# A change to a kernel

A Trainium2 kernel in raw Bass. Each change is traced through the code before it is run; then its result is given, and at the end why.

## The inputs

From the reference program:

~~~python
D_MODEL = 2048
BATCH = 1
SEQ = 512
DEPTH = 1
DEC_BATCH = 8
DEC_SEQ = 8
PAST_LEN = 4096
PAGE_SIZE = 128
N_META = 16
MIX_W = D_MODEL
RET_HEADS = 4
RET_DK = (MIX_W // 2) // RET_HEADS
RET_DV = (MIX_W // 2) // RET_HEADS
RET_CHUNK = 128
RET_THETA = 10000.0
SWA_HD = 64
SWA_HEADS = (MIX_W // 2) // SWA_HD
SWA_KV_HEADS = 2
SWA_GROUP = SWA_HEADS // SWA_KV_HEADS
WINDOW = 128
BUF_LEN = min(WINDOW, PAST_LEN)
ROPE_THETA = 500000.0
ROT_DIM = SWA_HD // 4
FFN_HIDDEN = -(-8 * D_MODEL // (3 * 256)) * 256
ALPHA = (2.0 * DEPTH) ** 0.25
BETA = (8.0 * DEPTH) ** -0.25
LN_EPS = 1e-5
NEG_INF = -1e30
PROJ_SIZES = (RET_HEADS * RET_DK, RET_HEADS * RET_DK, RET_HEADS * RET_DV, RET_HEADS * RET_DV,
              SWA_HEADS * SWA_HD, SWA_KV_HEADS * SWA_HD, SWA_KV_HEADS * SWA_HD)
PROJ_W = sum(PROJ_SIZES)
kernel_name = "hymba_retention_swa_sink_deepnorm_step"
_drawn_inputs = setup_inputs
def setup_inputs(seed: int = 0) -> dict:
    key = jax.random.key(seed)
    ks = jax.random.split(key, 20)
    f32 = jnp.float32
    nrm = lambda k, shape, s: jax.random.normal(k, shape, f32) * s
    return {
        "x_prompt": nrm(ks[0], (BATCH, SEQ, D_MODEL), 1.0),
        "x_sample": nrm(ks[1], (DEC_BATCH, DEC_SEQ, D_MODEL), 1.0),
        "state_ret": nrm(ks[2], (DEPTH, DEC_BATCH, RET_HEADS, RET_DK, RET_DV), 0.5),
        "cache_swa_k": nrm(ks[3], (DEPTH, DEC_BATCH, BUF_LEN, SWA_KV_HEADS, SWA_HD), 1.0),
        "cache_swa_v": nrm(ks[4], (DEPTH, DEC_BATCH, BUF_LEN, SWA_KV_HEADS, SWA_HD), 1.0),
        "meta_tokens": nrm(ks[5], (N_META, D_MODEL), 1.0),
        "ln_emb_g": 1.0 + nrm(ks[6], (D_MODEL,), 0.02),
        "ln_emb_b": nrm(ks[7], (D_MODEL,), 0.02),
        "w_in": nrm(ks[8], (DEPTH, D_MODEL, PROJ_W), D_MODEL ** -0.5),
        "w_out": nrm(ks[9], (DEPTH, MIX_W, D_MODEL), BETA * MIX_W ** -0.5),
        "swa_sinks": nrm(ks[10], (DEPTH, SWA_HEADS), 0.5),
        "ln_mix_g": 1.0 + nrm(ks[11], (DEPTH, D_MODEL), 0.02),
        "ln_mix_b": nrm(ks[12], (DEPTH, D_MODEL), 0.02),
        "w_ffn_gate": nrm(ks[13], (DEPTH, D_MODEL, FFN_HIDDEN), D_MODEL ** -0.5),
        "w_ffn_up": nrm(ks[14], (DEPTH, D_MODEL, FFN_HIDDEN), D_MODEL ** -0.5),
        "w_ffn_down": nrm(ks[15], (DEPTH, FFN_HIDDEN, D_MODEL), BETA * FFN_HIDDEN ** -0.5),
        "ln_ffn_g": 1.0 + nrm(ks[16], (DEPTH, D_MODEL), 0.02),
        "ln_ffn_b": nrm(ks[17], (DEPTH, D_MODEL), 0.02),
    }
def setup_inputs(seed=0):
    import zlib
    import numpy as np
    out = dict(_drawn_inputs(seed))
    spreads = {}
    factors = {'swa_sinks': 8.0,
     'ln_mix_g': 2.794,
     'ln_mix_b': 2.792,
     'ln_ffn_g': 2.906,
     'ln_ffn_b': 2.826}
    for name, (base, spread) in spreads.items():
        noise = np.random.default_rng([zlib.crc32(name.encode()), seed]).standard_normal(out[name].shape)
        drawn = base * np.exp(spread * noise) if base else spread * noise
        out[name] = __import__('jax').numpy.asarray(drawn.astype(out[name].dtype))
    for name, factor in factors.items():
        out[name] = (out[name] * factor).astype(out[name].dtype)
    return out
~~~

## The kernel

This version passes the check below. Parts that the changes do not touch are left out, as marked.

~~~python
from contextlib import ExitStack, contextmanager
import numpy as np
import concourse.bass as bass
from concourse import mybir
F32 = mybir.dt.float32
F32R = mybir.dt.float32r
ALU = mybir.AluOpType
ACT = mybir.ActivationFunctionType
AX_X = mybir.AxisListType.X
P = 128
D = 2048
SEQ, N_META = 512, 16
DEC_B, DEC_T = 8, 8
PAST = 4096
HEADS, DK = 4, 256
# ... lines 16 to 21 left out
T = TP + TS
NT = T // 2
KT = D // P
KP = 4
SLOTS = 4
# ... lines 27 to 30 left out
RET_BLOCKS = 8
# ... lines 32 to 43 left out
def shape_constants():
# ... lines 45 to 52 left out
    swa_rot = np.zeros((P, 2, T), f)
    swa_rot[:, 0] = 1.0
    swap = np.zeros((P, P), f)
    for b in (0, HD):
        for i in range(half):
            swa_rot[b + i, 0] = swa_rot[b + half + i, 0] = np.cos(sang[i])
            swa_rot[b + i, 1] = -np.sin(sang[i])
            swa_rot[b + half + i, 1] = np.sin(sang[i])
# ... lines 61 to 66 left out
    gam = 1.0 - 2.0 ** (-5.0 - np.arange(HEADS, dtype=np.float64))
    hc = np.zeros((HEADS, P, HC_W + HS_W), np.float64)
# ... lines 69 to 72 left out
    for h in range(HEADS):
# ... lines 74 to 97 left out
    return {
        "c_ret_rot": ret_rot, "c_swa_rot": swa_rot, "c_perm": perm, "c_head": hc.astype(f),
        "c_mask_p": mask_p, "c_mask_c": mask_c, "c_mask_n": mask_n, "c_ident": np.eye(P, dtype=f),
    }
class Count:
    def __init__(self, eng, sem):
        self.eng, self.sem, self.base, self.n = eng, sem, 0, 0
    def link(self, ins, met=None):
        self.n += 1
        ins.then_inc(self.sem, 1)
        value = self.base + self.n
        if met is not None and not isinstance(value, int):
            value = self.eng.to_reg(value)
            self.eng.wait_ge(met, 1)
        self.eng.wait_ge(self.sem, value)
# ... lines 113 to 119 left out
def hymba_step_kernel(nc, I, O):
    with ExitStack() as ctx:
# ... lines 122 to 144 left out
        PIECE = KP * P * 4
        raw = at("raw", [P, SLOTS, KP, P], R4)
        wh = at("wh", [P, SLOTS, KP, P], R4 + SLOTS * PIECE, F32R)
        wl = at("wl", [P, SLOTS, KP, P], R4 + 2 * SLOTS * PIECE, F32R)
        keep = Area(R4 + 3 * SLOTS * PIECE, END)
# ... lines 150 to 183 left out
        swa_rot = sa("swa_rot", [P, 2, T])
# ... lines 185 to 193 left out
        z_raw = sa("z_raw", [P, T])
        z_tmp = sa("z_tmp", [P, T])
        z_rot = sa("z_rot", [P, T])
# ... lines 197 to 221 left out
        fu = ta("fu", [P, T])
        G = ctx.enter_context(nc.psum_tensor("G", [P, 2, 2, 512], F32))
        A = ctx.enter_context(nc.psum_tensor("A", [P, 4, 512], F32))
        def gt(par):
            return G[:, par, :, 0:NT]
        def halves(ap):
            return ap.rearrange("p (h t) -> p h t", h=2)
        def f32(ap):
            return ap.bitcast(F32)
        def sem(name):
            return ctx.enter_context(nc.semaphore(name))
        def in_col(what, i, n=1):
            return slice(100 + 5 * i + what, 100 + 5 * i + what + n)
        ST6, MV, VE, SD, RS = slice(0, 24), slice(24, 26), slice(26, 27), slice(27, 28), slice(28, 29)
        raw_in = [sem(f"raw_in{i}") for i in range(SLOTS)]
        s_hi, s_lo, s_pe = sem("s_hi"), sem("s_lo"), sem("s_pe")
        g_free = [sem(f"g_free{i}") for i in range(2)]
        dve_c, act_c, pool_c = sem("dve_c"), sem("act_c"), sem("pool_c")
        s_const, s_vecT, s_vec = sem("s_const"), sem("s_vecT"), sem("s_vec")
        x_in = [sem(f"x_in{i}") for i in range(len(IN_TILES))]
        s_ve0, s_sd0, s_xn, s_xtr, s_xf, s_xh, s_xl = (sem(n) for n in ("s_ve0", "s_sd0", "s_xn", "s_xtr", "s_xf", "s_xh", "s_xl"))
        s_rot_in, s_hc, s_st_in, s_st_out = sem("s_rot_in"), sem("s_hc"), sem("s_st_in"), sem("s_st_out")
        s_kq, s_ropev, s_ropep, s_kvT, s_kv, s_sc, s_mask = (sem(n) for n in ("s_kq", "s_ropev", "s_ropep", "s_kvT", "s_kv", "s_sc", "s_mask"))
# ... lines 245 to 251 stand in the diff
        c_k = [sem(f"c_k{i}") for i in range(CACHE_SLOTS)]
        s_cm, s_kT, s_kTe, s_cl, s_clx, s_cneg, s_cexp, s_cpn, s_ctr, s_cpt, s_cpv, s_os, s_osm, s_omh, s_oml = (
            sem(n) for n in ("s_cm", "s_kT", "s_kTe", "s_cl", "s_clx", "s_cneg", "s_cexp", "s_cpn", "s_ctr", "s_cpt", "s_cpv", "s_os", "s_osm", "s_omh", "s_oml"))
        s_kv_out = sem("s_kv_out")
        s_ones, s_yr, s_acc, s_mu, s_mean, s_dif, s_sq, s_accq, s_var, s_vs, s_sdl, s_rstd, s_nrm, s_h32, s_hh, s_hl, s_yba = (
            sem(n) for n in ("s_ones", "s_yr", "s_acc", "s_mu", "s_mean", "s_dif", "s_sq", "s_accq", "s_var", "s_vs", "s_sdl", "s_rstd", "s_nrm", "s_h32", "s_hh", "s_hl", "s_yba"))
        s_sg, s_fu, s_fh, s_fl, s_add, s_otr, s_ote, s_gb, s_vo, s_so, s_no, s_go, s_bo, s_dout = (
            sem(n) for n in ("s_sg", "s_fu", "s_fh", "s_fl", "s_add", "s_otr", "s_ote", "s_gb", "s_vo", "s_so", "s_no", "s_go", "s_bo", "s_dout"))
        B_SWA = RET_BLOCKS * HEADS
        B_OUT = B_SWA + 10
        B_FFN = B_OUT + KT
        GU, DN = 2 * KP, KT // KP
        B_LOOP = B_FFN + GU
        LOOPS = (GROUPS - 1) // 2
        B_LAST = B_LOOP + LOOPS * 2 * (GU + DN)
        U_IN = KT // 2
        U_OUT = U_IN + B_OUT // 2
        U_OUT2 = U_OUT + KT // 2
        U_FFN = U_OUT2 + KT // 2
        U_LOOP = U_FFN + KP
        U_LAST = U_LOOP + LOOPS * 2 * (KP + KT // 2)
        w_in, w_out = I["w_in"][0], I["w_out"][0]
        w_gate, w_up, w_down = I["w_ffn_gate"][0], I["w_ffn_up"][0], I["w_ffn_down"][0]
# ... lines 275 to 280 left out
        def wait_apart(eng, s, count, met=s_vec, n=1):
            if isinstance(count, int):
                eng.wait_ge(s, count)
                return
            count = eng.to_reg(count)
            eng.wait_ge(met, n)
            eng.wait_ge(s, count)
        block = ctx.enter_context(nc.Block())
        @block.sync
        def _(sp_):
            def pieces(b, src, col):
                for q in range(SLOTS):
                    wait_apart(sp_, s_lo, b * 4 + (q + 1), s_lo, 4)
                    sp_.dma_start(raw[:, q], src[q * 512:(q + 1) * 512, bass.ds(col, P)].rearrange(
                        "(k p) n -> p k n", p=P)).then_inc(raw_in[q], 16)
            def down(b, g, rb):
                for q in range(SLOTS):
                    sp_.wait_ge(s_lo, b * 4 + (q + 1))
                    sp_.dma_start(raw[:, q], w_down[bass.ds(g * 512, 512), bass.ds(rb * 512 + q * P, P)].rearrange(
                        "(k p) n -> p k n", p=P)).then_inc(raw_in[q], 16)
            def out_pieces(b, i, half):
                for q in range(SLOTS):
                    wait_apart(sp_, s_lo, b * 4 + (q + 1), s_lo, 4)
                    r0 = half * (D // 2) + q % 2 * 512
                    sp_.dma_start(raw[:, q], w_out[r0:r0 + 512, bass.ds(i * 256 + q // 2 * P, P)].rearrange(
# ... lines 306 to 313 left out
            with sp_.Fori(0, HEADS) as h:
                for z, col in enumerate(ret_cols(h)):
                    pieces(h * RET_BLOCKS + z, w_in, col)
            pieces(B_SWA, w_in, SK_COL)
            pieces(B_SWA + 1, w_in, SV_COL)
            with sp_.Fori(0, 8) as j:
                pieces(j + (B_SWA + 2), w_in, j * P + SQ_COL)
            for half in range(2):
                with sp_.Fori(0, KT // 2) as i:
                    out_pieces(i + (B_OUT + half * (KT // 2)), i, half)
            for p in range(2 * SLOTS):
                sp_.wait_ge(s_lo, B_FFN * 4 + (p + 1))
                sp_.dma_start(raw[:, p % SLOTS], (w_gate, w_up)[p % 2][p // 2 * 512:(p // 2 + 1) * 512, 0:P].rearrange(
                    "(k p) n -> p k n", p=P)).then_inc(raw_in[p % SLOTS], 16)
# ... lines 328 to 336 left out
        def _(pe):
            def piece(b, q, par, use, hi, lo, first=False, ks=(0, KP)):
                if ks[0] == 0:
                    pe.wait_ge(s_lo, b * 4 + (q + 5))
                    if q == 0:
                        pe.wait_ge(g_free[par], use)
                if first:
                    pe.wait_ge(s_xl, 4 * q + 4)
                for k in range(*ks):
                    kk = KP * q + k
                    for w, x, one in ((wh, hi, kk == 0), (wh, lo, False), (wl, hi, False)):
                        for n in range(2):
                            mm = pe.matmul(G[:, par, n, 0:NT], w[:, q, k, :], x[:, kk, n * NT:(n + 1) * NT],
                                           start=one, stop=(kk == KT - 1 and w is wl))
                if ks[1] == KP:
                    mm.then_inc(s_pe, 1)
            def tile(b, par, use, hi, lo, **kw):
                for q in range(SLOTS):
                    piece(b, q, par, use, hi, lo, **kw)
            def down(b, gs, use, then=None):
                for q in range(SLOTS):
                    pe.wait_ge(s_lo, b * 4 + (q + 5))
                    pe.wait_ge(g_free[q % 2], use + q // 2)
                    for k in range(KP):
                        for w, x, one in ((wh, fh, k == 0), (wh, fl, False), (wl, fh, False)):
                            for n in range(2):
                                mm = pe.matmul(G[:, q % 2, n, 0:NT], w[:, q, k, :], x[:, gs, k, n * NT:(n + 1) * NT],
                                               start=one, stop=(k == KP - 1 and w is wl))
# ... lines 365 to 367 left out
            def out_piece(b, q, use, half, ks=(0, KP)):
                if ks[0] == 0:
                    pe.wait_ge(s_lo, b * 4 + (q + 5))
                    if q % 2 == 0:
                        pe.wait_ge(g_free[q // 2], use)
                for k in range(*ks):
                    kk = half * (KT // 2) + q % 2 * KP + k
                    for w, x, one in ((wh, mh, q % 2 == 0 and k == 0), (wh, ml, False), (wl, mh, False)):
                        for n in range(2):
                            mm = pe.matmul(G[:, q // 2, n, 0:NT], w[:, q, k, :], x[:, kk, n * NT:(n + 1) * NT],
                                           start=one, stop=(q % 2 == 1 and k == KP - 1 and w is wl))
# ... lines 379 to 382 left out
            for k in range(KT):
                if k >= 2:
                    pe.wait_ge(g_free[k % 2], k // 2)
# ... lines 386 to 482 left out
            def values_keys_queries(h, last=None):
                for z in range(6):
                    for q in range(SLOTS):
                        piece(h * RET_BLOCKS + z, q, z % 2, h * 4 + (U_IN + z // 2), xh, xl, first=(last is None and z == 0))
                        if last is not None:
                            sample_step(last, 4 * z + q)
            def prompt(h):
                for t in range(8):
                    z = 6 + t // 4
                    piece(h * RET_BLOCKS + z, t % 4, z % 2, h * 4 + (U_IN + 3), xh, xl)
# ... lines 493 to 500 left out
            with pe.Fori(0, HEADS - 1) as i:
                values_keys_queries(i + 1, i)
                prompt(i + 1)
            for i in range(SAMPLE_STEPS):
                b = B_SWA + i // 4
                piece(b, i % 4, b % 2, U_IN + b // 2, xh, xl)
                sample_step(HEADS - 1, i)
            def swap(src, bank):
                for n in range(2):
                    mm = pe.matmul(A[:, bank + n, 0:NT], perm[:, src, :], (z_raw if src == 0 else z_rot)[:, n * NT:(n + 1) * NT],
                                   start=True, stop=True)
                return mm
            piece(B_SWA + 3, 0, 1, U_IN + B_SWA // 2 + 1, xh, xl)
            pe.wait_ge(s_swc, 16 * 4)
            pe.wait_ge(g_free[0], U_IN + B_SWA // 2 + 1)
            pe.wait_ge(s_ret, HEADS)
            swap(0, 0).then_inc(s_ev, 1)
            piece(B_SWA + 3, 1, 1, 0, xh, xl)
            pe.wait_ge(g_free[1], U_IN + B_SWA // 2 + 1)
# ... lines 520 to 522 left out
            tr.then_inc(s_ev, 1)
            piece(B_SWA + 3, 2, 1, 0, xh, xl)
            pe.wait_ge(s_rot, 1)
            swap(1, 0).then_inc(s_ev, 1)
            pe.wait_ge(s_evd, 1)
            pe.transpose(A[:, 2, 0:P], z_rot[:, TP - P:TP], ident[:, :])
            pe.transpose(A[0:TS, 2, P:2 * P], z_rot[:, TP:T], ident[:, :]).then_inc(s_ev, 1)
            piece(B_SWA + 3, 3, 1, 0, xh, xl)
            pe.wait_ge(s_evd, 2)
            swap(2, 0).then_inc(s_ev, 1)
            def logits(j, n):
# ... lines 534 to 539 left out
                for i in range(2):
                    mm = pe.matmul(A[0:w, 2 + i, c0:c0 + k1 - k0],
                                   z_rot[i * HD:(i + 1) * HD, t0:t0 + w], k2[i * HD:(i + 1) * HD, kv, k0:k1],
                                   start=True, stop=True)
                mm.then_inc(s_l, 1)
# ... lines 545 to 568 left out
            def ret_out_piece(p, ks=(0, KP)):
                out_piece(B_OUT + p // 4, p % 4, U_OUT + p // 4, 0, ks)
            for j in range(8):
                def half_piece(i):
                    ks = (0, KP // 2) if i % 2 == 0 else (KP // 2, KP)
                    if j < 6:
                        piece(B_SWA + 4 + j, i // 2, j % 2, U_IN + (B_SWA + 4 + j) // 2, xh, xl, ks=ks)
# ... lines 576 to 581 left out
                pe.wait_ge(g_free[j % 2], U_IN + (B_SWA + 2 + j) // 2 + 1)
# ... lines 583 to 624 left out
            def cache_logits(b):
                pe.wait_ge(s_kTe, b + 1)
                if b == 0:
                    pe.wait_ge(s_qs, 16 * 16)
# ... lines 629 to 667 left out
            def column_sums(x, bank=0):
                for n in range(2):
                    mm = pe.matmul(A[:, bank + n, 0:NT], ones[:, :], x[:, n * NT:(n + 1) * NT], start=True, stop=True)
                return mm
            pe.wait_ge(s_oml, 1)
            for q in range(SLOTS):
                out_piece(B_OUT + KT // 2, q, U_OUT2, 1)
# ... lines 675 to 677 left out
            with pe.Fori(1, KT // 2) as i:
                for q in range(SLOTS):
                    out_piece(i + (B_OUT + KT // 2), q, i + U_OUT2, 1)
# ... lines 681 to 693 left out
            for p in range(2 * SLOTS):
                pe.wait_ge(s_lo, B_FFN * 4 + (p + 5))
                if p < 2:
                    pe.wait_ge(g_free[p], U_FFN)
                pe.wait_ge(s_hl, KP * (p // 2) + KP)
                for k in range(KP):
                    kk = KP * (p // 2) + k
                    for w, x, one in ((wh, hh, kk == 0), (wh, hl, False), (wl, hh, False)):
                        for n in range(2):
                            mm = pe.matmul(G[:, p % 2, n, 0:NT], w[:, p % SLOTS, k, :], x[:, kk, n * NT:(n + 1) * NT],
                                           start=one, stop=(kk == KT - 1 and w is wl))
# ... lines 705 to 714 left out
            def turn_out(rb_, tts=range(len(TT))):
                for par in range(2):
                    pe.wait_ge(g_free[par], U_LAST + 2 * rb_ + 2)
# ... lines 718 to 730 left out
        def _(act):
            c = Count(act, act_c)
            def hi(b, q, free=True):
# ... lines 734 to 736 left out
                act.copy(wh[:, q], raw[:, q]).then_inc(s_hi, 1)
# ... lines 738 to 744 left out
            for i, n in enumerate(IN_TILES):
                act.wait_ge(s_ve0, i + 1)
                act.activation(small[0:n, in_col(3, i)], small[0:n, in_col(2, i)], ACT.Sqrt).then_inc(s_sd0, 1)
                act.wait_ge(s_xm, i + 1)
                act.activation(xin[0:n, i, :], xin[0:n, i, :], ACT.Identity, bias=small[0:n, in_col(4, i)],
                               scale=small[0:n, in_col(3, i)]).then_inc(s_xn, 1)
            for q in range(SLOTS):
# ... lines 752 to 754 left out
            for k in range(KT):
                act.wait_ge(g_free[k % 2], k // 2 + 1)
                act.copy(xh[:, k, :], xf[:, k % XF_SLOTS, :]).then_inc(s_xh, 1)
            def copy_tile(b, par, dst):
                act.wait_ge(s_pe, b * 4 + 4)
                return act.copy(halves(dst), gt(par))
# ... lines 761 to 785 left out
            def values_keys_queries(h, last=None):
                for z in range(6):
                    b = h * RET_BLOCKS + z
                    for q in range(SLOTS):
                        if q == 3:
# ... lines 791 to 794 left out
                            copy_tile(b, z % 2, dst).then_inc(g_free[z % 2], 1)
# ... lines 796 to 798 left out
            def prompt(h):
                act.wait_ge(s_hc, h * 16 + 16)
                for t in range(8):
                    b = h * RET_BLOCKS + 6 + t // 4
                    hi(b + 1, t % 4)
                    if t % 4 == 3:
                        act.wait_ge(s_pe, b * 4 + 4)
                        act.activation(halves(gate[:, t // 4, :]), gt(t // 4), ACT.Silu).then_inc(g_free[t // 4], 1)
# ... lines 807 to 812 left out
            with act.Fori(0, HEADS - 1) as i:
                values_keys_queries(i + 1, i)
                prompt(i + 1)
            for i in range(SAMPLE_STEPS):
                b = B_SWA + i // 4
                if i in (3, 7):
                    copy_tile(b, b % 2, (z_raw if i == 3 else sv_raw)[:, :]).then_inc(g_free[b % 2], 1)
                hi(b + 1, i % 4)
                sample_step(HEADS - 1, i)
            sample_step(HEADS - 1, SAMPLE_STEPS)
            b = B_SWA + 3
            hi(b + 1, 0)
            hi(b + 1, 1)
            act.wait_ge(s_ev, 2)
# ... lines 827 to 830 left out
            copy_tile(b - 1, 0, z_raw[:, :]).then_inc(g_free[0], 1)
            hi(b + 1, 2)
            act.wait_ge(s_ev, 3)
            act.copy(halves(k2[:, 0, :]), A[:, 0:2, 0:NT]).then_inc(s_evd, 1)
            act.wait_ge(s_ev, 4)
# ... lines 836 to 838 left out
            act.wait_ge(s_ev, 5)
            act.copy(halves(k2[:, 1, :]), A[:, 0:2, 0:NT]).then_inc(s_evd, 1)
# ... lines 841 to 865 left out
            act.wait_ge(s_st_out, 16 * DEC_B * HEADS)
            for j in range(8):
                b = B_SWA + 3 + j
# ... lines 869 to 877 left out
                if j < 7:
                    copy_tile(b, (j + 1) % 2, z_raw[:, :]).then_inc(g_free[(j + 1) % 2], 1)
# ... lines 880 to 900 left out
            def ret_hi(p):
                hi(B_OUT + 1 + p // 4, p % 4)
# ... lines 903 to 931 left out
            def square(r, par, done):
                act.wait_ge(g_free[par], done)
# ... lines 934 to 937 left out
            b = B_OUT + KT // 2
# ... lines 939 to 955 left out
            for r in range(KT):
                act.wait_ge(s_nrm, r + 1)
                c.link(act.activation(yb[:, r, :], ln_t[:, r % 2, :], ACT.Identity,
# ... lines 959 to 964 left out
            def gate_up(b0, gs, u0, m0=0):
                with act.Fori(m0, KP) as m:
# ... lines 967 to 969 left out
                    act.activation(halves(sg[:, :]), gt(0), ACT.Silu).then_inc(g_free[0], 1)
                    hi(b + 1, 3)
                    his(b + 2, range(3))
                    act.wait_ge(g_free[1], m + (u0 + 1))
# ... lines 974 to 979 left out
            act.activation(halves(sg[:, :]), gt(0), ACT.Silu).then_inc(g_free[0], 1)
            act.wait_ge(g_free[1], U_FFN + 1)
# ... lines 982 to 1008 left out
        def _(dve):
            c = Count(dve, dve_c)
            def lo(b, q):
                dve.wait_ge(s_hi, b * 4 + (q + 1))
                dve.tensor_tensor(wl[:, q], raw[:, q], f32(wh[:, q]), ALU.subtract).then_inc(s_lo, 1)
            def los(b, qs_):
                for q in qs_:
                    lo(b, q)
            dve.memset(small[:, 159:160], 0.0).then_inc(s_lo, 4)
            def in_scale(i):
                n = IN_TILES[i]
                dve.wait_ge(s_sd0, i + 1)
                c.link(dve.reciprocal(small[0:n, in_col(3, i)], small[0:n, in_col(3, i)]))
                dve.scalar_tensor_tensor(out=small[0:n, in_col(4, i)], in0=small[0:n, in_col(0, i)], scalar=-1.0,
                                         in1=small[0:n, in_col(3, i)], op0=ALU.mult, op1=ALU.mult).then_inc(s_xm, 1)
            for i, n in enumerate(IN_TILES):
# ... lines 1025 to 1029 left out
                c.link(ins)
                c.link(dve.bn_aggr(small[0:n, in_col(0, i, 2)], small[0:n, ST6]))
# ... lines 1032 to 1035 left out
            for k in range(KT):
# ... lines 1037 to 1040 left out
                for dst, src in ((x[:, 16:400], G[:, k % 2, 0, 0:384]), (x[:, 400:T], G[:, k % 2, 1, 0:192]),
                                 (x[:, 0:16], G[:, k % 2, 1, 192:208])):
                    ins = dve.tensor_scalar(dst, src, vec[:, 0, k:k + 1], vec[:, 1, k:k + 1], ALU.mult, ALU.add)
                ins.then_inc(g_free[k % 2], 1)
            def rope(x, out, count):
                for par in range(2):
                    dve.wait_ge(g_free[par], count)
                dve.tensor_tensor(rope_v[:, 0, :], x[:, 0, :], ret_rot[:, 0, :], ALU.mult)
                c.link(dve.tensor_tensor(rope_v[:, 1, :], x[:, 1, :], ret_rot[:, 1, :], ALU.mult))
                dve.tensor_tensor(out[:, 0, :], rope_v[:, 0, :], rope_v[:, 1, :], ALU.subtract).then_inc(s_ropev, 1)
            def masked(h, i):
                n = CHUNKS[i][1]
                dve.wait_ge(s_sc, h * NCH + (i + 1))
                if i == SMP:
                    dve.wait_ge(s_hcs, h * 16 + 16)
                    dve.tensor_tensor(st_s[:, :], A[0:n, 1, 0:n], hcs[0:n, 0:n], ALU.mult).then_inc(s_mask, 1)
# ... lines 1057 to 1059 left out
                dve.tensor_tensor(st[0:n, i % 2, 0:n], A[0:n, 1, 0:n], hc[0:n, 0:n], ALU.mult).then_inc(s_mask, 1)
            def norm(h, i):
# ... lines 1062 to 1064 left out
                c.link(dve.bn_stats(small[0:n, 0:6], src), met=s_vec)
                c.link(dve.bn_aggr(small[0:n, MV], small[0:n, 0:6]))
# ... lines 1067 to 1069 left out
                c.link(dve.reciprocal(small[0:n, RS], small[0:n, SD]))
                if i:
                    dve.wait_ge(s_yT, h * NCH + i)
                dve.tensor_scalar(yn[0:n, :], src, small[0:n, 24:25], small[0:n, RS],
                                  ALU.subtract, ALU.mult).then_inc(s_y, 1)
            def new_state(h, i):
# ... lines 1076 to 1079 left out
                else:
                    dve.scalar_tensor_tensor(out=state[:, :, :], in0=state[:, :, :], scalar=hc[:, HC_G:HC_G + 1],
                                             in1=sv, op0=ALU.mult, op1=ALU.add).then_inc(s_state, 1)
# ... lines 1083 to 1087 left out
            def own_keys(h, b):
                if b == 0:
                    dve.wait_ge(s_kv, h * NCH + NCH)
                dve.tensor_scalar(kb[0:TS, b % 2, :], kd_s[0:TS, :], hcs[0:TS, HS_KB + b:HS_KB + b + 1], None,
                                  ALU.mult).then_inc(s_kb, 1)
            def sample_state(h, b):
                bank = (3, 0)[b % 2]
                dve.wait_ge(s_sbp, h * DEC_B + (b + 1))
                dve.scalar_tensor_tensor(out=states[:, b], in0=states[:, b], scalar=hcs[:, HS_G:HS_G + 1],
                                         in1=A[:, bank, :].rearrange("p (k e) -> p k e", k=2),
                                         op0=ALU.mult, op1=ALU.add).then_inc(s_ss, 1)
            def sample_step(h, i):
# ... lines 1100 to 1109 left out
                elif i == 3 + DEC_B:
                    turned(h, SMP, bank=2)
                    dve.wait_ge(s_yTe, h * NCH + NCH)
                    for par in range(2):
                        dve.wait_ge(g_free[par], h * 4 + (U_IN + 4))
                    dve.tensor_tensor(ret_out[:, :, :], ret_out[:, :, :], gate[:, :, :], ALU.mult).then_inc(s_gated, 1)
                elif i == SAMPLE_STEPS:
                    dve.wait_ge(s_mh, h + 1)
                    dve.tensor_tensor(ml[:, bass.ds(h * 2, 2), :], ret_out[:, :, :], f32(mh[:, bass.ds(h * 2, 2), :]),
                                      ALU.subtract).then_inc(s_ret, 1)
            def values_keys_queries(h, last=None):
                for z in range(6):
                    b = h * RET_BLOCKS + z
                    for q in range(SLOTS):
                        lo(b + 1, q)
                        if last is not None:
                            sample_step(last, 4 * z + q)
                    if z in (3, 5):
                        rope(kq_raw, k_rot if z == 3 else q_rot, h * 4 + (U_IN + (2 if z == 3 else 3)))
            def prompt(h):
                dve.wait_ge(s_hc, h * 16 + 16)
                for t in range(8):
                    lo(h * RET_BLOCKS + (7 + t // 4), t % 4)
                    if 2 <= t:
                        masked(h, t - 2)
                    if 3 <= t:
                        norm(h, t - 3)
                        new_state(h, t - 3)
                    if 4 <= t:
                        turned(h, t - 4)
            dve.wait_ge(s_rot_in, 16)
            values_keys_queries(0)
            prompt(0)
            with dve.Fori(0, HEADS - 1) as i, c.loop(i, HEADS - 1, PER_HEAD):
                values_keys_queries(i + 1, i)
                prompt(i + 1)
            for i in range(SAMPLE_STEPS):
                lo(B_SWA + i // 4 + 1, i % 4)
                sample_step(HEADS - 1, i)
# ... lines 1149 to 1156 stand in the diff
            rotate(1, s_ev, 1)
            los(B_SWA + 4, range(1, 4))
            def soft_a(j, n):
                w = min(128, TP - 128 * n)
                c0, c1 = (128, 256) if n == 0 else (0, 144 if n == 4 else 256)
                s0 = 40 + 8 * ((j + n) % 2)
                l = lg[0:w, (j + n) % 2, :, c0:c1]
                dve.wait_ge(s_l, j * 5 + n + 1)
                dve.scalar_tensor_tensor(out=l, in0=A[0:w, 2:4, c0:c1],
                                         scalar=HD ** -0.5, in1=mask_p[0:w, None, c0:c1].to_broadcast([w, 2, c1 - c0]),
                                         op0=ALU.mult, op1=ALU.add).then_inc(s_lgx, 1)
                dve.wait_ge(s_lgx, j * 5 + n + 1)
                c.link(dve.tensor_reduce(small[0:w, s0:s0 + 2], l, AX_X, ALU.max))
                c.link(dve.tensor_tensor(small[0:w, s0:s0 + 2], small[0:w, s0:s0 + 2], sinks[0:w, 2 * j:2 * j + 2], ALU.max))
                c.link(dve.tensor_tensor(small[0:w, s0 + 2:s0 + 4], sinks[0:w, 2 * j:2 * j + 2], small[0:w, s0:s0 + 2],
                                         ALU.subtract))
                dve.tensor_scalar(small[0:w, s0:s0 + 2], small[0:w, s0:s0 + 2], -1.0, None, ALU.mult).then_inc(s_negm, 1)
            def soft_b(j, n):
                w = min(128, TP - 128 * n)
                c0, c1 = (128, 256) if n == 0 else (0, 144 if n == 4 else 256)
                s0 = 40 + 8 * ((j + n) % 2)
                dve.wait_ge(s_exp, j * 5 + n + 1)
                c.link(dve.tensor_tensor(small[0:w, s0 + 4:s0 + 6], small[0:w, s0 + 4:s0 + 6], small[0:w, s0 + 6:s0 + 8], ALU.add))
                c.link(dve.reciprocal(small[0:w, s0 + 4:s0 + 6], small[0:w, s0 + 4:s0 + 6]))
                for i in range(2):
                    ins = dve.tensor_scalar(lg[0:w, (j + n) % 2, i, c0:c1], lg[0:w, (j + n) % 2, i, c0:c1],
                                            small[0:w, s0 + 4 + i:s0 + 5 + i], None, ALU.mult)
                ins.then_inc(s_pn, 1)
            def mix_lo(j, n):
                w = min(128, TP - 128 * n)
                dve.wait_ge(s_smh, j * 5 + n + 1)
                dve.tensor_tensor(ml[:, 8 + j, 128 * n:128 * n + w], A[:, 1, 0:w], f32(mh[:, 8 + j, 128 * n:128 * n + w]),
                                  ALU.subtract).then_inc(s_sml, 1)
            def residual(p):
                if p % 2:
                    r = p // 2
                    dve.wait_ge(s_pe, B_OUT * 4 + (p + 1))
                    c.link(dve.tensor_tensor(yb[:, r, :], f32(xh[:, r, :]), f32(xl[:, r, :]), ALU.add))
                    dve.scalar_tensor_tensor(out=halves(yb[:, r, :]), in0=halves(yb[:, r, :]), scalar=ALPHA, in1=gt(r % 2),
                                             op0=ALU.mult, op1=ALU.add).then_inc(g_free[r % 2], 1)
            def ret_lo(p):
                lo(B_OUT + 1 + p // 4, p % 4)
# ... lines 1199 to 1207 stand in the diff
                    dve.wait_ge(s_qs, 32 * j)
                if j:
                    mix_lo(j - 1, 3)
                l_(0)
                rotate(2 + j, s_sw, 1 + j)
                soft_a(j, 0)
                if j:
                    mix_lo(j - 1, 4)
                soft_b(j, 0)
                l_(1)
                soft_a(j, 1)
                soft_b(j, 1)
                mix_lo(j, 0)
                soft_a(j, 2)
                l_(2)
                soft_b(j, 2)
                soft_a(j, 3)
                mix_lo(j, 1)
                soft_b(j, 3)
                soft_a(j, 4)
                l_(3)
                mix_lo(j, 2)
                soft_b(j, 4)
            def cache_soft_a(b):
                s0 = 60 + 8 * (b % 2)
                dve.wait_ge(s_cl, b + 1)
                dve.scalar_tensor_tensor(out=ls[:, b % 2, 0:P], in0=A[:, 1, 0:P], scalar=HD ** -0.5, in1=mask_c[:, :],
                                         op0=ALU.mult, op1=ALU.add)
                dve.scalar_tensor_tensor(out=ls[:, b % 2, P:P + TS], in0=A[:, 1, P:P + TS], scalar=HD ** -0.5,
                                         in1=mask_n[:, b, :], op0=ALU.mult, op1=ALU.add).then_inc(s_clx, 1)
                dve.wait_ge(s_clx, b + 1)
                c.link(dve.tensor_reduce(small[:, s0:s0 + 1], ls[:, b % 2, :], AX_X, ALU.max))
                c.link(dve.tensor_tensor(small[:, s0:s0 + 1], small[:, s0:s0 + 1], sink_s[:, :], ALU.max))
                c.link(dve.tensor_tensor(small[:, s0 + 1:s0 + 2], sink_s[:, :], small[:, s0:s0 + 1], ALU.subtract))
                dve.tensor_scalar(small[:, s0:s0 + 1], small[:, s0:s0 + 1], -1.0, None, ALU.mult).then_inc(s_cneg, 1)
            def cache_soft_b(b):
                s0 = 60 + 8 * (b % 2)
                dve.wait_ge(s_cexp, b + 1)
                c.link(dve.tensor_tensor(small[:, s0 + 2:s0 + 3], small[:, s0 + 2:s0 + 3], small[:, s0 + 3:s0 + 4], ALU.add))
# ... lines 1247 to 1252 stand in the diff
            mix_lo(7, 4)
            dve.wait_ge(s_cm, 16 * 3)
            for b in range(DEC_B + 1):
                if b:
                    ret_lo(next(ret_pieces))
                if b < DEC_B:
                    ret_lo(next(ret_pieces))
                    cache_soft_a(b)
                    cache_soft_b(b)
                if third_piece(b):
                    ret_lo(next(ret_pieces))
            for p in ret_pieces:
                ret_lo(p)
            dve.wait_ge(s_omh, 1)
            dve.tensor_tensor(ml[:, 8:16, TP:T], osm[:, :, :], f32(mh[:, 8:16, TP:T]), ALU.subtract).then_inc(s_oml, 1)
            dve.wait_ge(s_oml, 1)
            dve.memset(ones[:, :], 1.0 / D).then_inc(s_ones, 1)
            dve.memset(acc_s[:, :], 0.0).then_inc(s_ones, 1)
            dve.memset(acc_q[:, :], 0.0).then_inc(s_ones, 1)
            def complete(b, q, r):
                dve.wait_ge(s_sub, r + 1)
                dve.wait_ge(s_pe, b * 4 + (q + 1))
                y = yb[:, bass.ds(r, 1), :].rearrange("p o (h t) -> p (o h) t", h=2)
                dve.tensor_tensor(y, y, gt(q // 2), ALU.add).then_inc(g_free[q // 2], 1)
            b = B_OUT + KT // 2
            lo(b + 1, 0)
            dve.wait_ge(s_shp, 1)
            dve.tensor_scalar(halves(shift[:, :]), A[:, 0:2, 0:NT], float(KT), None, ALU.mult).then_inc(s_shift, 1)
            lo(b + 1, 1)
            complete(b, 1, 0)
            lo(b + 1, 2)
            lo(b + 1, 3)
            complete(b, 3, 1)
            with dve.Fori(1, KT // 2) as i:
                for q in range(SLOTS):
                    lo(i + (b + 1), q)
# ... lines 1289 to 1291 left out
            dve.tensor_copy(halves(mean[:, :]), A[:, 0:2, 0:NT]).then_inc(s_mean, 1)
            dve.wait_ge(s_msq, 1)
            dve.wait_ge(s_var, 1)
            dve.scalar_tensor_tensor(out=halves(rstd[:, :]), in0=A[:, 2:4, 0:NT], scalar=LN_EPS, in1=halves(msq[:, :]),
                                     op0=ALU.add, op1=ALU.subtract).then_inc(s_vs, 1)
            dve.wait_ge(s_sdl, 1)
            c.link(dve.reciprocal(rstd[:, :], rstd[:, :]))
            def first_lo(p):
                lo(B_FFN + 1 + p // 4, p % 4)
            def split_h(r):
                dve.wait_ge(s_hh, r + 1)
                dve.tensor_tensor(hl[:, r, :], yb[:, r, :], f32(hh[:, r, :]), ALU.subtract).then_inc(s_hl, 1)
            for r in range(KT):
                dve.wait_ge(s_cen, r + 1)
                dve.tensor_tensor(ln_t[:, r % 2, :], yb[:, r, :], rstd[:, :], ALU.mult).then_inc(s_nrm, 1)
# ... lines 1307 to 1315 left out
            def gate_up(b0, gs, u0, m0, first=0):
                with dve.Fori(first, KP) as m:
# ... lines 1318 to 1320 left out
                    dve.wait_ge(g_free[0], m + (u0 + 1))
                    dve.wait_ge(s_pe, b * 4 + 8)
                    dve.tensor_tensor(halves(fu[:, :]), gt(1), halves(sg[:, :]), ALU.mult).then_inc(g_free[1], 1)
                    lo(b + 2, 3)
                    dve.wait_ge(s_fh, m + m0 + 1)
                    dve.tensor_tensor(fl[:, gs, bass.ds(m, 1), :], fu[:, :].rearrange("p (o t) -> p o t", o=1),
                                      f32(fh[:, gs, bass.ds(m, 1), :]), ALU.subtract).then_inc(s_fl, 1)
# ... lines 1328 to 1331 left out
            def downs(b0):
                with dve.Fori(0, DN) as rb_:
                    b = rb_ + b0
                    for q in range(SLOTS):
                        add(b, q, bass.ds(rb_ * 4 + q, 1)).then_inc(g_free[q % 2], 1)
                        lo(b + 1, q)
            dve.wait_ge(s_yba, KT)
            dve.wait_ge(g_free[0], U_FFN + 1)
            dve.wait_ge(s_pe, B_FFN * 4 + 8)
            dve.tensor_tensor(halves(fu[:, :]), gt(1), halves(sg[:, :]), ALU.mult).then_inc(g_free[1], 1)
            lo(B_FFN + 2, 3)
            dve.wait_ge(s_fh, 1)
            dve.tensor_tensor(fl[:, 0, 0, :], fu[:, :], f32(fh[:, 0, 0, :]), ALU.subtract).then_inc(s_fl, 1)
# ... lines 1345 to 1358 left out
            for rb_ in range(DN):
                for q, tts in enumerate(((), (0,), (1, 2), (3, 4))):
                    add(B_LAST + rb_, q, slice(rb_ * 4 + q, rb_ * 4 + q + 1)).then_inc(g_free[q % 2], 1)
                    if rb_ < DN - 1:
                        lo(B_LAST + rb_ + 1, q)
                    if rb_ and tts:
                        out_stats(rb_ - 1, tts)
            c.link(out_stats(DN - 1))
            for tt, (t0, n) in enumerate(TT):
                c.link(dve.bn_aggr(small[0:n, 100 + 2 * tt:102 + 2 * tt], ostats[0:n, tt, :]))
# ... lines 1369 to 1371 left out
            for tt, (t0, n) in enumerate(TT):
                dve.wait_ge(s_so, tt + 1)
                c.link(dve.reciprocal(small[0:n, 80 + tt:81 + tt], small[0:n, 80 + tt:81 + tt]))
                c.link(dve.scalar_tensor_tensor(out=yo[0:n, tt, :], in0=yo[0:n, tt, :], scalar=small[0:n, 100 + 2 * tt:101 + 2 * tt],
                                                in1=g_row[0:n, :], op0=ALU.subtract, op1=ALU.mult))
                dve.scalar_tensor_tensor(out=yo[0:n, tt, :], in0=yo[0:n, tt, :], scalar=small[0:n, 80 + tt:81 + tt],
                                         in1=b_row[0:n, :], op0=ALU.mult, op1=ALU.add).then_inc(s_no, 1)
        @block.gpsimd
        def _(pool):
# ... lines 1381 to 1385 left out
            for k in range(KT):
                pool.wait_ge(s_xh, k + 1)
                pool.tensor_tensor(xl[:, k, :], xf[:, k % XF_SLOTS, :], f32(xh[:, k, :]), ALU.subtract).then_inc(s_xl, 1)
            pool.wait_ge(s_xl, KT)
            pool.dma_start(ret_rot[:, :, :], I["c_ret_rot"]).then_inc(s_rot_in, 16)
            def rope(x, out, count):
                for par in range(2):
                    pool.wait_ge(g_free[par], count)
                pool.tensor_tensor(rope_p[:, 0, :], x[:, 1, :], ret_rot[:, 0, :], ALU.mult)
                c.link(pool.tensor_tensor(rope_p[:, 1, :], x[:, 0, :], ret_rot[:, 1, :], ALU.mult))
# ... lines 1396 to 1408 left out
                pool.dma_start(O["ret_p"][0, 0, bass.ds(h, 1), :, :].rearrange("o (k p) e -> p (o k) e", p=P),
                               state[:, :, :]).then_inc(s_ps_out, 16)
                wait_apart(pool, s_ps_out, h * 16 + 16)
            def sample_states(h):
                for b in range(DEC_B):
                    wait_apart(pool, s_ss, h * DEC_B + (b + 1))
                    pool.dma_start(O["ret_s"][0, b, bass.ds(h, 1), :, :].rearrange("o (k p) e -> p (o k) e", p=P),
                                   states[:, b]).then_inc(s_st_out, 16)
            def ropes(h):
                rope(kq_raw, k_rot, h * 4 + (U_IN + 2))
                rope(kq_raw, q_rot, h * 4 + (U_IN + 3))
            head_constants(0)
            sample_inputs(0)
            ropes(0)
            with pool.Fori(0, HEADS - 1) as i, c.loop(i, HEADS - 1, 2):
                prompt_state(i)
                head_constants(i + 1)
                sample_states(i)
                wait_apart(pool, s_st_out, i * (16 * DEC_B) + 16 * DEC_B)
                sample_inputs(i + 1)
                ropes(i + 1)
            prompt_state(HEADS - 1)
            pool.dma_start(swa_rot[:, :, :], I["c_swa_rot"]).then_inc(s_swc, 16)
            pool.dma_start(perm[:, :, :], I["c_perm"]).then_inc(s_swc, 16)
# ... lines 1433 to 1438 stand in the diff
            pool.dma_start(kp, k_tok[:, 0, :]).then_inc(s_kv_out, 16)
            pool.dma_start(vp[0:112, :], v_tok[16:128, 3, :]).then_inc(s_kv_out, 16)
            pool.dma_start(vp[112:128, :], v_tok[0:16, 4, :]).then_inc(s_kv_out, 16)
            for b in range(DEC_B):
                r = slice(b * DEC_T, (b + 1) * DEC_T)
                for o, new, old in ((O["k_s"], k_tok[r, 1, :], I["cache_swa_k"]), (O["v_s"], v_tok[r, 5, :], I["cache_swa_v"])):
                    pool.dma_start(o[0, b, WINDOW - DEC_T:, :, :].rearrange("t k d -> t (k d)"), new).then_inc(s_kv_out, 16)
# ... lines 1446 to 1458 stand in the diff
                s = b % CACHE_SLOTS
                pool.dma_start(kc[:, s, :], I["cache_swa_k"][0, b].rearrange("t k d -> t (k d)")).then_inc(c_k[s], 16)
                pool.dma_start(vc[:, s, :], I["cache_swa_v"][0, b].rearrange("t k d -> t (k d)")).then_inc(c_k[s], 16)
            pool.dma_start(mask_c[:, :], I["c_mask_c"]).then_inc(s_cm, 16)
            pool.dma_start(sink_s[:, :], I["swa_sinks"].rearrange("o (h u) -> (o h) u", u=1)[:, None, :].to_broadcast([16, 8, 1]))\
                .then_inc(s_cm, 16)
            for b in range(CACHE_SLOTS):
                cached(b)
            pool.wait_ge(s_sml, 40)
            pool.wait_ge(s_qs, 16 * 16)
            pool.dma_start(mask_n[:, :, :], I["c_mask_n"]).then_inc(s_cm, 16)
            for b in range(CACHE_SLOTS, DEC_B):
                cached(b)
            pool.wait_ge(s_os, 1)
            for kv in range(2):
                for i in range(2):
                    pool.dma_start(osm[i * HD:(i + 1) * HD, kv * 4:kv * 4 + 4, :], os_[kv * HD:(kv + 1) * HD, i:8:2, :])\
                        .then_inc(s_osm, 16)
            pool.wait_ge(s_ones, 3)
            pool.memset(small[:, 158:159], 0.0).then_inc(s_acc, 1)
            acc_o = acc_s[:, :].rearrange("p (o t) -> p o t", o=1)
            def less_shift(r):
                pool.tensor_tensor(yb[:, bass.ds(r, 1), :], yb[:, bass.ds(r, 1), :],
                                   shift[:, :].rearrange("p (o t) -> p o t", o=1), ALU.subtract).then_inc(s_sub, 1)
            def sums(i, par, r, ahead):
                pool.wait_ge(g_free[par], i + (U_OUT2 + 1))
# ... lines 1485 to 1503 left out
            for r in range(KT):
                pool.tensor_tensor(yb[:, r, :], yb[:, r, :], mean[:, :], ALU.subtract).then_inc(s_cen, 1)
            for r in range(KT):
                pool.wait_ge(s_hl, r + 1)
                pool.tensor_scalar(yb[:, r, :], yb[:, r, :], ALPHA, None, ALU.mult).then_inc(s_yba, 1)
# ... lines 1509 to 1517 left out
            pool.wait_ge(s_ps_out, 16 * HEADS)
            pool.wait_ge(s_st_out, 16 * DEC_B * HEADS)
_INS = ["x_prompt", "x_sample", "state_ret", "cache_swa_k", "cache_swa_v", "meta_tokens", "ln_emb_g", "ln_emb_b",
        "w_in", "w_out", "swa_sinks", "ln_mix_g", "ln_mix_b", "w_ffn_gate", "w_ffn_up", "w_ffn_down", "ln_ffn_g", "ln_ffn_b"]
_OUTS = [("y_p", (1, SEQ, D)), ("y_s", (DEC_B, DEC_T, D)), ("ret_p", (1, 1, HEADS, DK, DK)), ("k_p", (1, 1, WINDOW, 2, HD)),
         ("v_p", (1, 1, WINDOW, 2, HD)), ("ret_s", (1, DEC_B, HEADS, DK, DK)), ("k_s", (1, DEC_B, WINDOW, 2, HD)),
         ("v_s", (1, DEC_B, WINDOW, 2, HD))]
def kernel(**inputs):
# ... lines 1526 to 1530 left out
    ins = {n: nc.dram_tensor(f"in_{n}", a.shape, F32, kind="ExternalInput").ap() for n, a in arrays.items()}
# ... lines 1532 to 1535 left out
~~~

## The check

Each version is built for the chip and then run in the instruction-level simulator with its race detector on. The run must end, and the outputs must be finite and agree with the reference within bounds. A version can fail by a data race, a semaphore race, a deadlock, NaN or inf, wrong values, a read of memory that it has not written, or a refusal by the build. The simulator fills memory that was never written with NaN and refuses most reads of bytes that still belong to an earlier tile. The race detector takes semaphore waits and drains, with what follows from them, as order. Queue order serves between TensorE's matmuls and transposes, except in the row-tile case below; on another engine it does not order a compute instruction's write after an earlier compute instruction's read, whatever the distance. It also counts as data races, when nothing orders them, two engines on one PSUM bank and 32-partition quadrant, reads included; two matmuls from different row tiles of one tiling mode into one bank and quadrant; and two Pool instructions in which different Q7 cores both read or both write the same 16 partitions, the cores being counted from each operand's start partition. A wait on an engine's compute instruction covers its earlier compute instructions. Most reads of SBUF or PSUM bytes last written under another tensor's name are refused, padding included.

## Change 1, to the kernel above

~~~diff
--- before.py
+++ after.py
@@ -245,7 +245,7 @@
         s_out, s_ve, s_sd, s_y, s_stp, s_state, s_yT, s_yTe = (sem(n) for n in ("s_out", "s_ve", "s_sd", "s_y", "s_stp", "s_state", "s_yT", "s_yTe"))
         s_xsp, s_xs, s_kb, s_sbp, s_ss, s_gate, s_gated, s_mh, s_ret = (sem(n) for n in ("s_xsp", "s_xs", "s_kb", "s_sbp", "s_ss", "s_gate", "s_gated", "s_mh", "s_ret"))
         s_ps_out, s_hcs = sem("s_ps_out"), sem("s_hcs")
-        s_xm = sem("s_xm")
+        s_xm, s_zc = sem("s_xm"), sem("s_zc")
         s_shp, s_shift, s_sub, s_cen, s_msq = (sem(n) for n in ("s_shp", "s_shift", "s_sub", "s_cen", "s_msq"))
         s_swc, s_zr, s_sw, s_rot, s_ev, s_evd = (sem(n) for n in ("s_swc", "s_zr", "s_sw", "s_rot", "s_ev", "s_evd"))
         s_l, s_lgx, s_negm, s_exp, s_pn, s_tr, s_pt, s_pv, s_smh, s_sml, s_qs = (sem(n) for n in ("s_l", "s_lgx", "s_negm", "s_exp", "s_pn", "s_tr", "s_pt", "s_pv", "s_smh", "s_sml", "s_qs"))
@@ -1149,8 +1149,8 @@
             sample_step(HEADS - 1, SAMPLE_STEPS)
             def rotate(count, sem_, val):
                 dve.wait_ge(sem_, val)
-                dve.tensor_tensor(halves(z_tmp[:, :]), A[:, 0:2, 0:NT], halves(swa_rot[:, 1, :]), ALU.mult)
-                c.link(dve.tensor_tensor(z_rot[:, :], z_raw[:, :], swa_rot[:, 0, :], ALU.mult))
+                c.link(dve.tensor_tensor(halves(z_tmp[:, :]), A[:, 0:2, 0:NT], halves(swa_rot[:, 1, :]), ALU.mult))
+                dve.wait_ge(s_zc, count)
                 dve.tensor_tensor(z_rot[:, :], z_rot[:, :], z_tmp[:, :], ALU.add).then_inc(s_rot, 1)
             dve.wait_ge(s_swc, 16 * 4)
             lo(B_SWA + 4, 0)
@@ -1199,9 +1199,7 @@
                 residual(p)
             dve.wait_ge(s_st_out, 16 * DEC_B * HEADS)
             for j in range(8):
-                b = B_SWA + 5 + j
                 def l_(q):
-                    lo(b, q)
                     if j >= 6:
                         residual(4 * (j - 6) + q)
                 if j:
@@ -1247,6 +1245,7 @@
                 c.link(dve.reciprocal(small[:, s0 + 2:s0 + 3], small[:, s0 + 2:s0 + 3]))
                 dve.tensor_scalar(ls[:, b % 2, :], ls[:, b % 2, :], small[:, s0 + 2:s0 + 3], None, ALU.mult).then_inc(s_cpn, 1)
             ret_pieces = iter(range(8, 4 * (KT // 2)))
+            dve.wait_ge(s_lo, (B_OUT + 3) * 4 + 4)
             ret_lo(next(ret_pieces))
             mix_lo(7, 3)
             ret_lo(next(ret_pieces))
@@ -1433,6 +1432,12 @@
             pool.dma_start(mask_p[:, :], I["c_mask_p"]).then_inc(s_swc, 16)
             pool.dma_start(sinks[:, :], I["swa_sinks"].to_broadcast([P, 16])).then_inc(s_swc, 16)
             sample_states(HEADS - 1)
+            def cosines(count):
+                pool.tensor_tensor(z_rot[:, :], z_raw[:, :], swa_rot[:, 0, :], ALU.mult).then_inc(s_zc, 1)
+            pool.wait_ge(s_swc, 16 * 4)
+            pool.wait_ge(s_ret, HEADS)
+            pool.wait_ge(g_free[0], U_IN + B_SWA // 2 + 1)
+            cosines(1)
             pool.wait_ge(s_evd, 3)
             kp = O["k_p"][0, 0].rearrange("t k d -> t (k d)")
             vp = O["v_p"][0, 0].rearrange("t k d -> t (k d)")
@@ -1446,13 +1451,25 @@
             for o, old in ((O["k_s"], I["cache_swa_k"]), (O["v_s"], I["cache_swa_v"])):
                 pool.dma_start(o[0, :, 0:WINDOW - DEC_T].rearrange("b t k d -> b (t k d)"),
                                old[0, :, DEC_T:].rearrange("b t k d -> b (t k d)")).then_inc(s_kv_out, 16)
+            def lo(b, q):
+                pool.wait_ge(s_hi, b * 4 + (q + 1))
+                pool.tensor_tensor(wl[:, q], raw[:, q], f32(wh[:, q]), ALU.subtract).then_inc(s_lo, 1)
+            pool.wait_ge(s_lo, (B_SWA + 5) * 4 + 4)
             for j in range(8):
                 kv = j // 4
+                pool.wait_ge(g_free[j % 2], U_IN + (B_SWA + 2 + j) // 2 + 1)
+                if j:
+                    pool.wait_ge(s_l, j * 5)
+                    pool.wait_ge(s_qs, 32 * j)
+                cosines(2 + j)
+                lo(B_SWA + 5 + j, 0)
                 pool.wait_ge(s_rot, 2 + j)
                 for i in range(2):
                     pool.dma_start(qs[kv * HD:(kv + 1) * HD, :, 2 * (j % 4) + i, :],
                                    z_rot[i * HD:(i + 1) * HD, TP:T].rearrange("p (b t) -> p b t", b=DEC_B))\
                         .then_inc(s_qs, 16)
+                for q in range(1, SLOTS):
+                    lo(B_SWA + 5 + j, q)
             def cached(b):
                 if b >= CACHE_SLOTS:
                     pool.wait_ge(s_cpv, b - CACHE_SLOTS + 1)
~~~

### Trace

1. Hunks in order.
 - 245: adds semaphore `s_zc`.
 - 1149: `rotate` on VectorE keeps the sine product into `z_tmp`, now linked. It drops the cosine product into `z_rot`, waits `s_zc` at `count`, then adds.
 - 1199: drops `b` and `lo(b, q)` from `l_`, so 32 increments of `s_lo` leave VectorE.
 - 1247: VectorE waits `s_lo` at `(B_OUT + 3) * 4 + 4`.
 - 1433: Pool gets `cosines`, three waits and `cosines(1)`.
 - 1446: Pool gets `lo`, a wait on `s_lo`, and per j waits on `g_free`, `s_l`, `s_qs`, then `cosines(2 + j)` and four `lo` calls around the `qs` DMAs.

2. Semaphore `s_lo`. The memset gives 4 and each `lo` gives 1, so after `lo(b, q)` the value is 4 + 4b + q + 1. With `B_SWA` = 32 and `B_OUT` = 42, VectorE's last call before the loop is `los(B_SWA + 4, range(1, 4))`, reaching 4 + 144 + 4 = 152. Pool waits for (37)*4 + 4 = 152. Equal.
 Pool then does blocks 37 (j = 0), 40 (j = 3) and 44 (j = 7), four each: 152 + 32 = 184. VectorE waits for 45*4 + 4 = 184. Its next call is `ret_lo(8)`, block 42 + 1 + 2 = 45. No block is skipped or done twice.

3. Can a wait on `s_lo` be met by different increments, now that two engines raise it? Pool raises it only after all VectorE increments up to 152, and VectorE resumes only after all of Pool's. Each increment therefore has one place in the sequence. SyncE and TensorE thresholds meet the same values as before. Closed by the two handover waits.

4. Operands of Pool's `lo`: `raw`, `f32(wh)` and `wl` are SBUF tiles of 128 partitions, all starting at partition 0. GpSimd may not touch PSUM, by the Trainium skill's PSUM page, and none is there. The same form already runs on Pool as `xl[:, k, :], xf..., f32(xh[:, k, :])`. `cosines` uses `z_rot`, `z_raw` and `swa_rot`, SBUF with equal shapes [P, T]. Each core keeps its own 16 partitions throughout, so no two cores share partitions.

5. Data order in `lo`. `pool.wait_ge(s_hi, b * 4 + (q + 1))` makes the ScalarE copy of that slot land first, and that copy follows the load of `raw`. The earlier matmuls reading `wl[:, q]` must also be done. The waits inside `hi` are left out, but ScalarE overwrites `wh[:, q]`, read by the same piece, so whatever frees `wh` precedes `s_hi`. The matmul that raises `s_pe` is the piece's last, a `wl` one. TensorE completes in program order, as the skill's TensorE page states. Refilling `raw` waits on `s_lo`. No gap appears in printed lines.

6. `cosines(1)`. `s_swc` at 64 covers four DMAs: `swa_rot`, `perm`, `mask_p`, `sinks`. `g_free[0]` at U_IN + 17 is raised by ScalarE's copy of block 32 into `z_raw` (i = 3, `b % 2` = 0). Are earlier users of the bytes under `z_rot` finished? `s_ret` at HEADS closes the last retention step on VectorE. TensorE's `swap(0, 0)`, whose `s_ev` gated the old write, itself waits on just these three semaphores. The area layout is left out; no printed user escapes these waits.

7. `rotate(1, s_ev, 1)`. The link makes `z_tmp` visible and `wait_ge(s_zc, 1)` makes Pool's `z_rot` visible before the add. Without such a wait a same-engine read would be stale, by the VectorE page of the Trainium skill; the link is now on the product that is still local. Counts: `rotate` uses 1, then 2 + j up to 9, and `cosines` is called with 1, then 2 to 9, each raising by one. They agree, and the number of links per `rotate` stays one.

8. `cosines(2)`, j = 0. Who still reads the old `z_rot`? TensorE's `swap(1, 0)`, the two transposes and `swap(2, 0)`. Pool has passed `wait_ge(s_evd, 3)`; the third increment follows ScalarE's `wait_ge(s_ev, 5)`, raised by `swap(2, 0)`. All readers are done. `z_raw` holds block 34 once `g_free[0]` is U_IN + 18; Pool waits U_IN + 34//2 + 1 = U_IN + 18. Good.

9. Middle trip j = 3. `g_free[1]` at U_IN + 37//2 + 1 = U_IN + 19: ScalarE's copy at j = 2 of b = 37, parity 1. `s_l` at 15 covers all five logits of trips 0 to 2, the TensorE readers of `z_rot`. `s_qs` at 96 covers the six DMAs of trips 0 to 2. VectorE's previous add is behind Pool's own `wait_ge(s_rot, 4)` of trip 2. Last trip j = 7: `g_free[1]` at U_IN + 41//2 + 1 = U_IN + 21, `s_l` 35, `s_qs` 224. All match.

10. Can ScalarE overwrite `z_raw` while Pool reads it? ScalarE's waits before those copies are in omitted lines. The old `z_raw` read on VectorE preceded the add, and now the add waits `s_zc`. Any VectorE signal from the add or later therefore carries Pool's read as well. Closed for such a signal; the exact wait line is unseen.

11. `z_tmp` is rewritten on VectorE after the previous add read it. Later linked instructions in `soft_a`, whose waits cover the earlier add, stand between trips. For `rotate(2)`, VectorE waits `s_sw`, and TensorE, ahead of that swap, waits the ScalarE copy and has passed `pe.wait_ge(s_rot, 1)`. Closed.

12. Deadlock? Trip j: Pool's cosine needs `z_raw`, logits of j − 1 and DMAs of j − 1, none needing Pool's trip j. Then `lo(37 + j, 0)` needs `hi`, which VectorE formerly awaited before `rotate(2 + j)`, so it does not need that rotation. `s_rot` 2 + j then needs `s_sw` and the `s_zc` already raised. The remaining three `lo` calls feed the next block's pieces; for instance piece 36 + j of TensorE uses Pool's trip j − 1. For j = 7, TensorE pieces of block 43 need residuals 1 and 3 from j = 6; those stay in `l_`. VectorE's wait for 184 comes after residuals 4 to 7. No cycle.

13. Lost waits on `s_hi` in VectorE. `residual` has its own `s_pe` wait; `mix_lo` has `s_smh`; `soft_a` has `s_l`. For `lg`, `mix_lo(j - 1, 3)` precedes `soft_a(j, 0)` and `mix_lo(j - 1, 4)` precedes `soft_a(j, 1)`, same slots. `soft_a(j, 3)` precedes `mix_lo(j, 1)` and leans on `s_l`; the TensorE order of transposes against logits is left out. No printed line shows a hazard that only the removed wait covered.

14. Weighing. Counts meet at both handovers, the new `z_rot` writer is fenced by `s_evd`, `s_l`, `s_qs` and `s_rot`, and its result by `s_zc`. The riskiest new access is `cosines(2 + j)` overwriting `z_rot`, closed by `pool.wait_ge(s_l, j * 5)` with `pool.wait_ge(s_qs, 32 * j)`. What stays open is order once gained transitively through VectorE's `lo` in omitted lines. The forecast is a pass, with a data race the likeliest alternative.

Verdict before the run: it passes the check (chance of passing: 80 in 100).

### Result

The version failed with a data race.

~~~text
RaceCondition: Single-core race (core 0)
WRITE(z_rot_103) without proper synchronization with prior op READ(z_rot_103) which is PE instruction #4042, but this WRITE is only synchronized with PE instructions through #4041.
Prior Instruction I-3840 :  PE Matmult wait:S[s_evd]>=2 out=[dt.float32@A_set:[[2048, 128], [1, 296]]] in=[dt.float32@z_rot_103_set:[[592, 128], [1, 296]], dt.float32@perm_93_set+256:[[384, 128], [1, 128]]] start_tensor_calc=True stop_tensor_calc=True tile_size=(128, 128) tile_position=(0, 0) 
Current Instruction I-12741 :  PL TensorTensor wait:S[g_free0]>=26 out=[dt.float32@z_rot_103_set:[[592, 128], [1, 592]]] in=[dt.float32@z_raw_101_set:[[592, 128], [1, 592]], dt.float32@swa_rot_92_set:[[1184, 128], [1, 592]]] op=AluOpType.mult  update:S[s_zc]++1
Prior Instruction Traceback:
  File
~~~

## Trying a fix

The unsynchronized write is Pool's `cosines(2)` at j = 0, whose `g_free0` wait is 8 + 18 = 26. The prior read, #4042, waits `s_evd` at 2 and takes `perm` at +256: it is the first matmul of `swap(2, 0)`. Step 8 took the third `s_evd` increment for the copy after `s_ev` 5. Likely the left-out lines raise it after `s_ev` 2 and 4, so that copy makes the fourth. The handover at `s_lo` 152 likely reaches the piece before the swap, #4041. The change moved the `z_rot` write to Pool without a fence for this swap. TensorE raises `s_ev` at two swaps' ends and two transposes' ends before `swap(2, 0)` makes it 5. Waiting there names the reader itself and rests on no hidden `s_evd` count. Later trips have `s_l`. The message's traceback is cut.

~~~diff
--- before.py
+++ after.py
@@ -1456,4 +1456,5 @@
                 pool.tensor_tensor(wl[:, q], raw[:, q], f32(wh[:, q]), ALU.subtract).then_inc(s_lo, 1)
             pool.wait_ge(s_lo, (B_SWA + 5) * 4 + 4)
+            pool.wait_ge(s_ev, 5)
             for j in range(8):
                 kv = j // 4
~~~

`s_ev` at 5 is raised by the second matmul of `swap(2, 0)`, so it covers #4042 and the earlier swaps and transposes that read `z_rot`. That swap needs only `s_evd` 2 and pieces fed by VectorE, not Pool's loop, so no cycle arises. No count changes. What remains is a second race behind the first, over `z_raw` or `lg` in left-out lines; a pass is more likely. Chance of passing: 77 in 100.

The patched version passed the check.

The pass confirms that ordering the overwrite after `swap(2, 0)` closes the race, and the patched version was not run on a chip. It does not confirm the try's guesses at left-out lines: which copy raises `s_evd` third, and what `s_lo` at 152 reaches. The patch cures the fault and keeps the whole change. It gives up only the illegal overlap of that swap with Pool's write. A higher `s_evd` count might also serve, but rests on hidden lines.

## Why change 1 failed

The check's rule decides: between two engines only semaphore waits and drains, with what follows from them, give order. Before the change the cosine product stood behind `rotate`'s `s_sw` wait, likely met by a later TensorE swap, and such a wait covers that engine's earlier reads. No wait held Pool's write back until TensorE had read `z_rot`, so a chip could compute a wrong `k2[:, 1, :]` (not run).

The trace in hindsight. Step 8 visited the right access and listed the right reader, then closed it on an ordinal that was assumed, not counted.

The printed waits point elsewhere. TensorE takes `pe.wait_ge(s_evd, 1)` before transposing into bank 2 and `pe.wait_ge(s_evd, 2)` before `swap(2, 0)` overwrites banks 0 and 1. The second wait does new work for those banks if the `k2[:, 0, :]` copy is increment 2. The evacuation after `act.wait_ge(s_ev, 4)` is then the natural third, and likely what Pool's DMAs from `k_tok` and `v_tok` need; `k2[:, 1, :]` is not needed there.

Comparing `cosines(2)` with the wait it left behind, `s_sw` at 1, would have raised the same question. Step 14's "fenced by `s_evd`" inherits the error, and its riskiest-access line names `s_l` and `s_qs`, which j = 0 skips.

To carry over. When a write moves to another engine, see for every wait that stood before it which accesses to the same bytes it covered, and where there are any, carry it over unless another wait on the new engine covers them. On the first loop trip, where guarded waits are skipped, work out which increment each remaining semaphore value stands for before trusting it to cover the last reader.
